# A change to a kernel

A Trainium2 kernel in raw Bass. Each change is traced through the code before it is run; then its result is given, and at the end why.

## The inputs

From the reference program:

~~~python
D_MODEL = 1024
BATCH = 1
SEQ = 256
DEPTH = 2
MLA_HEADS = 8
MLA_NOPE = 64
MLA_ROPE = 32
MLA_V = 64
Q_LORA = 384
KV_LORA = 256
ROPE_BASE = 10000.0
DSA_HEADS = 8
DSA_DIM = 64
IDX_HEADS = 8
IDX_DIM = 32
TOPK_MAX = 256
D_MIX = MLA_HEADS * MLA_V + DSA_HEADS * DSA_DIM
N_EXPERTS = 16
N_GROUPS = 4
EXPERTS_PER_GROUP = N_EXPERTS // N_GROUPS
TOP_K_EXPERTS = 2
GROUP_SCORE_K = 2
D_FF_EXPERT = 512
ALPHA = (2.0 * DEPTH) ** 0.25
BETA = (8.0 * DEPTH) ** -0.25
Q_BLOCK = 128
LN_EPS = 1e-5
RMS_EPS = 1e-6
SPLIT_SIZES = (Q_LORA, KV_LORA, MLA_ROPE, DSA_HEADS * DSA_DIM, DSA_DIM, DSA_DIM,
               IDX_HEADS * IDX_DIM, IDX_DIM, IDX_HEADS)
SPLIT_POINTS = tuple(int(v) for v in np.cumsum(SPLIT_SIZES)[:-1])
IN_COLS = int(sum(SPLIT_SIZES))
DSA_V_START = int(sum(SPLIT_SIZES[:5]))
N_A_LAYERS = DEPTH // 2
N_B_LAYERS = DEPTH - N_A_LAYERS
HG_HEADS = 8
HG_DIM = D_MODEL // HG_HEADS
HG_CHUNK = 32
SW_Q_HEADS = 16
SW_KV_HEADS = 4
SW_WINDOW = 128
REL_BUCKETS = 32
def setup_inputs(seed=0):
    out = dict(first_inputs(seed))
    for name, value in second_inputs(seed + 1).items():
        if name != "x":
            out[name + "_2"] = value
    return out
def setup_inputs(seed=0):
    import zlib
    import numpy as np
    out = dict(_drawn_inputs(seed))
    spreads = {}
    factors = {'q_norm_g': 8.0,
     'kv_norm_g': 8.0,
     'router_bias': 3.987,
     'hgrn_lb_logits_2': 4.801,
     'hgrn_gnorm_w_2': 30.892,
     'swa_sinks_2': 24.175,
     'rel_bias_2': 4.093,
     'ffn_conv_b_2': 8.0}
    for name, (base, spread) in spreads.items():
        noise = np.random.default_rng([zlib.crc32(name.encode()), seed]).standard_normal(out[name].shape)
        drawn = base * np.exp(spread * noise) if base else spread * noise
        out[name] = __import__('jax').numpy.asarray(drawn.astype(out[name].dtype))
    for name, factor in factors.items():
        out[name] = (out[name] * factor).astype(out[name].dtype)
    return out
~~~

## The kernel

This version passes the check below. Parts that the changes do not touch are left out, as marked.

~~~python
from contextlib import ExitStack
import numpy as np
import concourse.bass as bass
from concourse import mybir
from concourse.alu_op_type import AluOpType as ALU
F32 = mybir.dt.float32
F32R = mybir.dt.float32r
I32 = mybir.dt.int32
U32 = mybir.dt.uint32
ACT = mybir.ActivationFunctionType
AX = mybir.AxisListType
P = 128
T = 256
NT = T // P
D = 1024
KD = D // P
DEPTH = 2
# ... lines 18 to 23 left out
QK = NOPE + ROPE
# ... lines 25 to 57 left out
DOWN = GC // 2
IN_UNIT = [0, 10]
# ... lines 60 to 65 left out
        self.place, self.before, self.step, self.turns = place, before, 0, 1
# ... lines 67 to 88 left out
def const_arrays():
# ... lines 90 to 94 left out
    ident = np.eye(P, dtype=np.float32)
    before = np.triu(np.ones((P, P), np.float32), 1)
# ... lines 97 to 266 left out
def build(nc, io, out):
    W, J, freed, order = plan()
    with ExitStack() as ctx:
# ... lines 270 to 272 left out
        def sem(name):
            if name not in sems:
                sems[name] = ctx.enter_context(nc.semaphore(name))
            return sems[name]
# ... lines 277 to 279 left out
        bank = [ctx.enter_context(nc.psum_tensor(f"bank{b}", [P, 512], F32)) for b in range(8)]
# ... lines 281 to 283 left out
        x_high = sb("x_high", [P, KD, T], F32R)
        x_low = sb("x_low", [P, KD, T], F32R)
        w_high = [sb(f"w_high{c}", [P, 2, KD, P], F32R) for c in range(2)]
        w_low = [sb(f"w_low{c}", [P, 2, KD, P], F32R) for c in range(2)]
        x_tok = sb("x_tok", [P, NT, D])
        res = sb("res", [P, NT, D])
        with ExitStack() as routed:
            onehot, tok_high = (routed.enter_context(nc.sbuf_tensor(*n, F32R)) for n in (("onehot", [P, NT, E * CAP]), ("tok_high", [P, NT, D])))
        with ExitStack() as feed:
            g_high, g_low = ([feed.enter_context(nc.sbuf_tensor(f"{n}{c}", [P, 2, T], F32R)) for c in range(2)] for n in ("g_high", "g_low"))
        xT = sb("xT", [P, KD, T])
        ln_gb = sb("ln_gb", [P, 2, D])
        ident = sb("ident", [P, P])
# ... lines 297 to 299 left out
        causal, negdist, before = tables[:, 0:NK], tables[:, NK:2 * NK], tables[:, 2 * NK:2 * NK + P]
# ... lines 301 to 393 left out
        def loaded(eng, name, i=None):
            u = W[name]
            v = 16 * (u.before + 1)
            eng.wait_ge(slot_full[u.place], v if i is None else v + i * (16 * u.step))
            return u
        def reuse(pe, name, i=None):
            u = J[name]
            if u.before > 0:
                pe.wait_ge(bank_free[u.place], at(u, i))
            return bank[u.place]
        def done(ins, name):
            ins.then_inc(bank_full[J[name].place], 1)
        def produced(eng, name, i=None):
            eng.wait_ge(bank_full[J[name].place], at(J[name], i, 1))
            return bank[J[name].place]
        def drained(ins, name):
            ins.then_inc(bank_free[J[name].place], 1)
        def evacuated(eng, name, i=None):
            eng.wait_ge(bank_free[J[name].place], at(J[name], i, 1))
        class Chain:
            def __init__(self, eng, name):
                self.eng, self.sem, self.n, self.base = eng, sem(name), 0, None
            def __call__(self, ins):
                self.n += 1
                ins.then_inc(self.sem, 1)
                self.eng.wait_ge(self.sem, self.n if self.base is None else self.base + self.n)
# ... lines 420 to 492 left out
        def _(sp):
            last, begun = {}, set()
            sp.dma_start(ident[:, :], io["c_ident"]).then_inc(sem("ident_in"), 16)
            for t in range(NT):
                sp.dma_start(x_tok[:, t, :], io["x"][0, P * t:P * (t + 1), :]).then_inc(sem(f"x_in{t}"), 16)
            def stream(name, i=None):
# ... lines 499 to 517 left out
                if name[1] == "f2":
                    for a, b, o, landed in ((C_KR, C_KR + ROPE, 0, sem("kr_in")), (C_IK, IN_COLS, ROPE, slot_full[u.place])):
                        sp.dma_start(slot(u, KD, N_KI)[:, :, o:o + b - a], rows_of(name, io["w_in"][name[0], :, a:b], KD)).then_inc(landed, 16)
# ... lines 521 to 523 left out
            def overflow(l, body):
# ... lines 525 to 534 left out
                for i, n in enumerate(("ln2_g", "ln2_b")):
                    sp.dma_start(ln_gb[:, i, :], io[n][l].unsqueeze(0).to_broadcast([P, D])).then_inc(sem("ln2_rows"), 16)
# ... lines 537 to 554 left out
        def _(pool):
# ... lines 556 to 563 left out
            def norm_rows(k, g, b):
                if k:
                    pool.wait_ge(sem("ln_done"), 2 * k)
                pool.dma_start(ln_gb[:, 0, :], g.unsqueeze(0).to_broadcast([P, D])).then_inc(sem("ln_rows"), 16)
                pool.dma_start(ln_gb[:, 1, :], b.unsqueeze(0).to_broadcast([P, D])).then_inc(sem("ln_rows"), 16)
# ... lines 569 to 571 left out
            pool.dma_start(rbias[:, :], io["router_bias"].unsqueeze(0).to_broadcast([P, E])).then_inc(sem("router_in"), 16)
# ... lines 573 to 589 left out
            pool.dma_start(gnorm[:, :], io["hgrn_gnorm_w_2"].to_broadcast([P, P])).then_inc(sem("gnorm_in"), 16)
            pool.dma_start(sinks[:, 0, :], io["swa_sinks_2"].to_broadcast([P, SWQ])).then_inc(sem("sinks_in"), 16)
# ... lines 592 to 607 left out
            for li, m in enumerate(LEVELS):
                for s in range(2):
# ... lines 610 to 612 left out
                    chain(nc.gpsimd.tensor_tensor(Sd[:, :, 0, :], Sd[:, :, 0, :], Pd[:, :, 1, m - 1:m].to_broadcast([P, nb, m]), ALU.mult))
                    nc.gpsimd.tensor_tensor(Pd[:, :, 1, :], Pd[:, :, 1, :], Pd[:, :, 0, m - 1:m].to_broadcast([P, nb, m]), ALU.mult)\
                        .then_inc(sem("decays"), 1)
            evacuated(pool, (2, "rb"))
            pool.dma_start(skew.rearrange("p (h n) -> h p n", h=SWQ), bias_rows.unsqueeze(1).to_broadcast([SWQ, P, NK])).then_inc(sem("skew_out"), 16)
# ... lines 618 to 627 left out
            nc.gpsimd.tensor_tensor(F["bias"], F["bias"], F["band"].unsqueeze(1).to_broadcast([P, SWQ, NK]), ALU.add).then_inc(sem("bias_ready"), 1)
# ... lines 629 to 633 left out
        def _(act):
            link = Chain(act, "act_chain")
            act.dma_start(rep[:, :, :], io["c_rep"]).then_inc(sem("rep_in"), 16)
            for l in range(DEPTH):
                act.dma_start(gain_rows[5 * l:5 * l + 3, :], io["q_norm_g"][l].rearrange("(a p) -> a p", p=P)).then_inc(sem("gains_in"), 16)
                act.dma_start(gain_rows[5 * l + 3:5 * l + 5, :], io["kv_norm_g"][l].rearrange("(a p) -> a p", p=P)).then_inc(sem("gains_in"), 16)
            def copy(dst, src):
                return nc.scalar.activation(dst, src, ACT.Copy)
            def split_slot(l, name, n):
# ... lines 643 to 664 stand in the diff
                def half(t, g):
                    b = produced(act, (l, f"yxT{t}{g}"))
                    drained(copy(xT[:, 4 * g:4 * g + 4, P * t:P * (t + 1)], b[:, :].rearrange("p (c n) -> p c n", c=4)), (l, f"yxT{t}{g}"))
                std_of(2 * l, 0)
                half(0, 0)
                half(0, 1)
                std_of(2 * l, 1)
# ... lines 672 to 676 left out
            def split_out(l, j):
# ... lines 678 to 681 left out
                copy(ring_half(w_high, j), out_half(l, j)).then_inc(sem("high_ready"), 1)
            def softmax_heads(l, heads, probs, probsT, outT, sink=False):
                for p in range(heads // 2 + 4):
                    if 0 <= p - 4:
                        b = produced(act, (l, f"O{p - 4}"))
                        if l < DEPTH:
# ... lines 688 to 690 left out
                    for k in (2 * p, 2 * p + 1) if p < heads // 2 else ():
# ... lines 692 to 694 left out
                        for t in range(NT):
                            w = probs[:, k % 6, K0[t]:K0[t] + KEYS[t]]
                            last = nc.scalar.activation(w, w, ACT.Exp, bias=negmax[:, k, t:t + 1], scale=-1.0, accum_out=rowsum[:, k, t:t + 1])
# ... lines 698 to 704 stand in the diff
                drained(copy(A["ikdk"][:, 1, :], b[:, T:2 * T]), (l, "ikdk"))
                if l == 0:
                    act.dma_start(causal, io["c_causal"]).then_inc(sem("masks_in"), 16)
# ... lines 708 to 710 left out
                def squares(name, parts):
                    b = produced(act, (l, name))
                    for i, (dst, sq, g) in enumerate(parts):
# ... lines 714 to 719 left out
                _, last = squares("c", [(A["kvaT"][:, 1, :], 4, 4)])
                drained(last, (l, "c"))
                split_slot(l, "a", IN_UNIT[l] + 2)
                b = produced(act, (l, "iq"))
                drained(copy(A["iqT"], b[:, :].rearrange("p (c n) -> p c n", c=2)), (l, "iq"))
                split_slot(l, "b", IN_UNIT[l] + 3)
# ... lines 726 to 733 left out
                _, last = squares("a", [(A["qaT"][:, 0, :], 0, 0), (A["qaT"][:, 1, :], 1, 1)])
# ... lines 735 to 740 left out
                split_slot(l, "d", IN_UNIT[l] + 4)
                _, last = squares("b", [(A["qaT"][:, 2, :], 2, 2), (A["kvaT"][:, 0, :], 3, 3)])
                drained(last, (l, "b"))
                split_slot(l, "e", IN_UNIT[l] + 5)
# ... lines 745 to 747 left out
                for i, n in enumerate("de"):
# ... lines 749 to 752 left out
                for t in range(NT):
                    for h in range(2):
                        b = produced(act, (l, f"q{t}{h}"))
                        from_, to = (x.rearrange("p (j n) -> p j n", n=2 * QK) for x in (b[:, 0:384], A["q_tok"][:, t, 384 * h:384 * (h + 1)]))
                        copy(to[:, :, 0:QK], from_[:, :, 0:QK])
                        copy(to[:, :, QK:QK + ROPE], from_[:, :, QK + NOPE:2 * QK])
                        drained(copy(to[:, :, QK + ROPE:2 * QK], from_[:, :, QK:QK + NOPE]), (l, f"q{t}{h}"))
# ... lines 760 to 822 left out
            transposed_split(None, 0, "in", whole=True)
            for l in range(DEPTH):
                mixer(l)
                norm_and_transposed(l)
                experts(l)
# ... lines 828 to 833 stand in the diff
                def split_rows(n):
                    u = loaded(act, (2, rows_name(n)))
                    for ab in range(2):
                        half = slice(SLOT // 2 * ab, SLOT // 2 * (ab + 1))
                        copy(flat(w_high[n % 2])[:, half], slots[u.place][:, half]).then_inc(sem("high_ready"), 1)
# ... lines 839 to 882 left out
            def split_ffn(l, j, i, c):
                for ab, n in enumerate("ab"):
                    raw = slot(loaded(act, (l, f"F{n}{j}"), i), KD, 256)
                    copy(w_high[c][:, ab, :, :], raw[:, :, P * c:P * (c + 1)]).then_inc(sem("high_ready"), 1)
            def split_down(l, i):
# ... lines 888 to 890 left out
                for k in range(2):
                    half = slice(SLOT // 2 * k, SLOT // 2 * (k + 1))
                    copy(flat(w_high[i % 2])[:, half], slots[u.place][:, half]).then_inc(sem("high_ready"), 1)
# ... lines 894 to 934 left out
            transposed_split(5, 2, "z", whole=True)
# ... lines 936 to 956 left out
            for t in range(NT):
                std_of(7, t)
        @block.vector
        def _(dve):
            link = Chain(dve, "dve_chain")
# ... lines 962 to 972 stand in the diff
                            ins = V.scalar_tensor_tensor(res[:, t, cols], x_tok[:, t, cols], ALPHA, b[:, :], ALU.mult, ALU.add)
                            drained(ins, (l, f"{y}{t}{h}"))
                            evacuated(dve, (l, f"{y}{t}{h}"))
                        last = V.bn_stats(ln_stats[:, t, h, :], res[:, t, cols])
                    link(last)
                    V.bn_aggr(ln_mv[:, t, :], ln_stats[:, t, :, :].rearrange("p a b -> p (a b)")).then_inc(sem("ln_moments"), 1)
                    dve.wait_ge(sem("ln_moments"), 2 * k + t + 1)
                    if k in (1, 3):
                        dve.wait_ge(sem("ln2_rows"), 32 * (k // 2 + 1))
                    else:
                        dve.wait_ge(sem("ln_rows"), 32 * ([0, 2, 4, 5, 6, 7].index(k) + 1))
                    link(V.scalar_tensor_tensor(res[:, t, :], res[:, t, :], ln_mv[:, t, 0:1], ln_gb[:, 0, :], ALU.subtract, ALU.mult))
                    dve.wait_ge(sem("ln_root"), 2 * k + t + 1)
                    link(V.reciprocal(ln_std[:, t:t + 1], ln_std[:, t:t + 1]))
                    for h, ready in enumerate(("ln_half", "ln_done")):
                        cols = slice(512 * h, 512 * (h + 1))
                        V.scalar_tensor_tensor(x_tok[:, t, cols], res[:, t, cols], ln_std[:, t:t + 1], ln_gb[:, 1, cols], ALU.mult, ALU.add)\
                            .then_inc(sem(ready), 1)
# ... lines 991 to 1006 left out
            def copy_probs(l, p, probsT):
                for k in (2 * p, 2 * p + 1):
                    b = produced(dve, (l, f"T{k}"))
# ... lines 1010 to 1017 stand in the diff
                    drained(V.tensor_tensor(x_low[x], b[:, :].rearrange("p (c n) -> p c n", c=4), x_high[x].bitcast(F32), ALU.subtract), (l, f"{y}xT{t}{g}"))
            def low_slot(l, name, n, parts=range(2)):
                raw = slot(W[(l, name)], KD, 256)
                for ab in parts:
# ... lines 1022 to 1029 stand in the diff
                dve.wait_ge(sem("high_ready"), 2 * OUT_UNIT[l] + j + 1)
                V.tensor_tensor(ring_half(w_low, j), out_half(l, j), ring_half(w_high, j).bitcast(F32), ALU.subtract).then_inc(sem("split"), 1)
            def low_mix(l, j):
                b = produced(dve, (l, f"O{j}"))
                dve.wait_ge(sem("mix_high"), HEADS * l + j + 1)
# ... lines 1035 to 1042 stand in the diff
                    dve.wait_ge(sem("masks_in"), 64)
                evacuated(dve, (l, "dviw"))
                for h in range(IDX_HEADS):
# ... lines 1046 to 1060 left out
                low_slot(l, "d", IN_UNIT[l] + 4)
                for _ in range(2):
                    pick()
                low_slot(l, "e", IN_UNIT[l] + 5)
                for _ in range(2):
# ... lines 1066 to 1068 left out
                V.tensor_tensor(A["qaT"], A["qaT"], A["rstd"][:, 0:1, :].to_broadcast([P, 3, T]), ALU.mult).then_inc(sem("latents"), 1)
                V.tensor_tensor(A["kvaT"], A["kvaT"], A["rstd"][:, 1:2, :].to_broadcast([P, 2, T]), ALU.mult).then_inc(sem("latents"), 1)
                half = ROPE // 2
                cos, sin = rope_cs[:, :, 0:half], rope_cs[:, :, half:ROPE]
                kr, first, second = A["krt"], A["rt"][:, 0:2, :], A["rt"][:, 2:4, :]
                V.tensor_tensor(first[:, :, 0:half], kr[:, :, 0:half], cos, ALU.mult)
                V.tensor_tensor(first[:, :, half:ROPE], kr[:, :, 0:half], sin, ALU.mult)
                V.tensor_tensor(second[:, :, 0:half], kr[:, :, half:ROPE], sin, ALU.mult)
                link(V.tensor_tensor(second[:, :, half:ROPE], kr[:, :, half:ROPE], cos, ALU.mult))
                for o in (ROPE, NOPE):
                    V.tensor_tensor(A["kr_tok"][:, :, o:o + half], first[:, :, 0:half], second[:, :, 0:half], ALU.subtract)
                    last = V.tensor_tensor(A["kr_tok"][:, :, o + half:o + ROPE], first[:, :, half:ROPE], second[:, :, half:ROPE], ALU.add)
                last.then_inc(sem("kr_roped"), 1)
                dve.wait_ge(sem("kr_roped"), l + 1)
                for _ in range(4, TOPK // 8):
# ... lines 1084 to 1112 left out
                drained(V.tensor_copy(kT[ROPE:NOPE, :, 1, :], b[ROPE:NOPE, 0:T].unsqueeze(1).to_broadcast([ROPE, HEADS // 2, T])), (l, "krT"))
# ... lines 1114 to 1134 left out
            def route(l):
# ... lines 1136 to 1169 left out
                V.tensor_tensor(gates[:, :, :], gates[:, :, :], wsum[:, :].unsqueeze(2).to_broadcast([P, NT, E]), ALU.mult).then_inc(sem("gates_ready"), 1)
# ... lines 1171 to 1226 left out
                                last = V.tensor_tensor(B["S"][:, t, 0:P].rearrange("p (e s) -> p e s", e=2),
                                                       rank[:, t, two].unsqueeze(2).to_broadcast([P, 2, CAP]),
                                                       pos[:, :].unsqueeze(1).to_broadcast([P, 2, CAP]), ALU.is_equal)
# ... lines 1230 to 1247 left out
                    V.tensor_copy(most[:, 3:4], most[:, 0:1]).then_inc(over(l, "done"), 1)
# ... lines 1249 to 1254 left out
            def recurrent():
# ... lines 1256 to 1264 left out
                V.tensor_tensor(lb[:, 0:2, :], lb[:, 0:2, :], lb[:, 2:3, :].to_broadcast([P, 2, 8]), ALU.subtract).then_inc(sem("lb_shifted"), 1)
# ... lines 1266 to 1272 left out
                def low_rows(n):
                    u = W[(2, rows_name(n))]
                    for ab in range(2):
                        half = slice(SLOT // 2 * ab, SLOT // 2 * (ab + 1))
                        dve.wait_ge(sem("high_ready"), 2 * (HG_UNIT + 8 + n) + ab + 1)
                        V.tensor_tensor(flat(w_low[n % 2])[:, half], slots[u.place][:, half], flat(w_high[n % 2])[:, half].bitcast(F32), ALU.subtract)\
                            .then_inc(sem("split"), 1)
# ... lines 1280 to 1301 left out
                def weigh_gates(h):
# ... lines 1303 to 1306 left out
                    link(V.tensor_tensor(g, g, gnorm[:, :].unsqueeze(1).unsqueeze(1).to_broadcast([P, NT, 4, P]), ALU.mult))
                for li, m in enumerate(LEVELS + [P]):
# ... lines 1309 to 1330 left out
                for t in range(NT):
# ... lines 1332 to 1335 left out
                    for s in range(2):
                        evacuated(dve, (2, f"R{t}{s}"))
                        o = C["O"][:, t, 512 * s:512 * (s + 1)].rearrange("p (h n) -> p h n", n=HG_DIM)
                        V.tensor_tensor(o, o, sums_of(t)[:, 4 * s:4 * s + 4].unsqueeze(2).to_broadcast([P, 4, P]), ALU.mult).then_inc(sem("recur_out"), 1)
                dve.wait_ge(sem("recur_out"), 4)
            def split_ffn(l, j, i, c):
                before_ = 2 * (FFN_UNIT[l] + c + (2 * STEPS - 2 if i is None else 2 * j)) + (0 if i is None else 8 * i)
                for ab, n in enumerate("ab"):
                    raw = slot(W[(l, f"F{n}{j}")], KD, 256)
                    dve.wait_ge(sem("high_ready"), before_ + (ab + 1))
                    V.tensor_tensor(w_low[c][:, ab, :, :], raw[:, :, P * c:P * (c + 1)], w_high[c][:, ab, :, :].bitcast(F32), ALU.subtract)\
                        .then_inc(sem("split"), 1)
            def low_down(l, i):
                raw = slots[W[(l, f"Fw{i}")].place]
                for k in range(2):
                    half = slice(SLOT // 2 * k, SLOT // 2 * (k + 1))
                    dve.wait_ge(sem("high_ready"), 2 * (FFN_UNIT[l] + 2 * STEPS + i) + k + 1)
                    V.tensor_tensor(flat(w_low[i % 2])[:, half], raw[:, half], flat(w_high[i % 2])[:, half].bitcast(F32), ALU.subtract).then_inc(sem("split"), 1)
# ... lines 1354 to 1360 stand in the diff
                    base = (l - 2) * STEPS + (STEPS - 1 if i is None else j)
                    more = 0 if i is None else 2 * i
                    w = F["cws"][:, j % 2, :].rearrange("p (k a c) -> p k a c", k=4, a=2)
                    if i is None:
# ... lines 1365 to 1388 left out
                    for c in range(2):
# ... lines 1390 to 1393 left out
                        if i is None:
# ... lines 1395 to 1404 left out
                step(2, None, None)
                for i in range(2, DOWN):
                    low_down(l, i)
# ... lines 1408 to 1414 stand in the diff
            dve.wait_ge(sem("sinks_in"), 16)
            link(V.tensor_scalar(sinks[:, 1, :], sinks[:, 0, :], -1.0, None, ALU.mult))
            low_tokens(2, "z", 4)
# ... lines 1418 to 1420 left out
            for p in range(SWQ // 2 + 2):
                for k in (2 * p, 2 * p + 1) if p < SWQ // 2 else ():
                    softmax_scores(3, k, G["prob"], SWD ** -0.5, G["bias"][:, k, :], sink=True)
                if 1 <= p <= SWQ // 2:
                    reciprocals(3, p - 1, sink=True)
                if p >= 2:
# ... lines 1427 to 1433 stand in the diff
        def _(pe):
            mm = nc.tensor.matmul
            def product(dst, lhs, rhs, n):
                for c in range(n):
                    last = mm(dst, lhs(c), rhs(c), start=(c == 0), stop=(c == n - 1))
                return last
            def tok(t):
                return slice(P * t, P * (t + 1))
# ... lines 1442 to 1454 stand in the diff
                for p in range(n // 2 + 3):
                    if p < n // 2:
                        bs = [reuse(pe, (l, f"S{2 * p + i}")) for i in range(2)]
                        for t in range(NT):
                            for i in range(2):
                                last = score(2 * p + i, t, bs[i][:, K0[t]:K0[t] + KEYS[t]])
                                if t == NT - 1:
                                    done(last, (l, f"S{2 * p + i}"))
                    if p >= 3:
# ... lines 1464 to 1467 left out
                        for c, t in enumerate((0, 0, 1)):
# ... lines 1469 to 1473 left out
                    if 0 <= p - 2 < n // 2:
                        j = p - 2
                        pe.wait_ge(sem("probs_ready"), pairs_before[l] + j + 1)
                        for k in (2 * j, 2 * j + 1):
                            b = reuse(pe, (l, f"T{k}"))
                            for c in range(3):
                                last = nc.tensor.transpose(b[:, tok(c)], probs[:, k % 6, tok(c)], ident[:, :])
                            done(last, (l, f"T{k}"))
            def project_out(l, y, mixT, names):
# ... lines 1483 to 1490 stand in the diff
            def split_out(l):
                bs = [[reuse(pe, (l, f"y{t}{h}")) for h in range(2)] for t in range(NT)]
                def block(j, t, h):
                    c, dst = slice(512 * h, 512 * (h + 1)), bs[t][h][:, :]
                    high, low = (ring_half(w, j)[:, c] for w in (w_high, w_low))
                    mm(dst, x_high[:, j, tok(t)], high, start=(j == 0), stop=False)
                    mm(dst, x_high[:, j, tok(t)], low, start=False, stop=False)
                    last = mm(dst, x_low[:, j, tok(t)], high, start=False, stop=(j == KD - 1))
                    if j == KD - 1:
                        done(last, (l, f"y{t}{h}"))
                    return last
                def ready(j):
                    evacuated(pe, (l, f"O{j}"))
                    pe.wait_ge(sem("split"), 2 * OUT_UNIT[l] + j + 1)
                for j in range(4):
                    ready(j)
# ... lines 1507 to 1510 left out
                for j, h in ((4, 0), (5, 0), (6, 0), (4, 1), (5, 1), (7, 0), (6, 1), (7, 1)):
                    if h == 0:
                        ready(j)
# ... lines 1514 to 1517 left out
            def split_product(dst, high, low):
                for k in range(KD):
                    mm(dst, high[:, k, :], x_high[:, k, :], start=(k == 0), stop=False)
                    mm(dst, high[:, k, :], x_low[:, k, :], start=False, stop=False)
                    last = mm(dst, low[:, k, :], x_high[:, k, :], start=False, stop=(k == KD - 1))
                return last
            def passes(dst, n, ab, kinds, t=None, first=False, last=False):
                x = slice(0, T) if t is None else tok(t)
                d = dst[:, T * ab:T * (ab + 1)] if t is None else dst[:, T * ab + P * t:T * ab + P * (t + 1)]
                for k in range(KD):
                    for kind in kinds:
                        weight = (w_low if kind == "w" else w_high)[n % 2][:, ab, k, :]
                        ins = mm(d, weight, (x_low if kind == "x" else x_high)[:, k, x], start=(first and k == 0 and kind == "h"),
                                 stop=(last and k == KD - 1 and kind == kinds[-1]))
                return ins
            def transposes_out(l, y):
                for t in range(NT):
                    for g in range(2):
                        evacuated(pe, (l, f"{y}xT{t}{g}"))
            def narrow(l, t):
                pe.wait_ge(sem("x_whole"), 4 * l + 2 * t + 2)
                if t == 0:
                    s2 = slot(loaded(pe, (l, "f2")), KD, N_KI)
                    pe.wait_ge(sem("kr_in"), 16 * (l + 1))
                    b = reuse(pe, (l, "ikdk"))
                else:
                    s2, b = slot(W[(l, "f2")], KD, N_KI), bank[J[(l, "ikdk")].place]
                product(b[0:N_KI, tok(t)], lambda c: s2[:, c, :], lambda c: xT[:, c, tok(t)], KD)
                return b
            def pair(l, name, n):
                b = reuse(pe, (l, name))
                for i in range(2):
                    pe.wait_ge(sem("split"), 2 * n + i + 1)
                    last = split_product(b[:, T * i:T * (i + 1)], w_high[n % 2][:, i, :, :], w_low[n % 2][:, i, :, :])
# ... lines 1552 to 1560 stand in the diff
                pair(l, "iq", IN_UNIT[l] + 1)
                b = reuse(pe, (l, "dviw"))
                evacuated(pe, (l, "ikdk"))
                for t in range(NT):
                    nc.tensor.transpose(b[:, tok(t)], A["ikdk"][:, 1, tok(t)], ident[:, :])
                for t in range(NT):
                    o = T + N_KI * t
                    last = nc.tensor.transpose(b[:, o:o + N_KI], A["ikdk"][0:N_KI, 0, tok(t)], ident[0:N_KI, 0:N_KI])
# ... lines 1569 to 1573 left out
                mm(b[:, 0:T], rep[IK, 0, :], A["ikdk"][IK, 0, :], start=True, stop=True)
                done(mm(b[:, T:2 * T], rep[0:HD, 1, :], A["ikdk"][0:HD, 1, :], start=True, stop=True), (l, "rep"))
                pair(l, "a", IN_UNIT[l] + 2)
# ... lines 1577 to 1584 left out
                pair(l, "b", IN_UNIT[l] + 3)
# ... lines 1586 to 1590 left out
                pair(l, "d", IN_UNIT[l] + 4)
                pair(l, "e", IN_UNIT[l] + 5)
# ... lines 1593 to 1600 left out
                for t in range(NT):
                    last = nc.tensor.transpose(b[0:QK, tok(t)], A["kr_tok"][:, t, :], ident[:, :])
# ... lines 1603 to 1684 left out
            def experts(l):
                def tokens(j, n):
                    b = reuse(pe, (l, f"G{j}{n}"))
                    for i in range(2):
                        parts = [(x, t) for t in range(NT) for x in (tok_high, tok_low)]
# ... lines 1690 to 1693 left out
                def first_tokens():
                    bs = [reuse(pe, (l, f"G0{n}")) for n in range(4)]
                    busy(bs[0], 2)
                    def parts(n, i, some):
# ... lines 1698 to 1721 left out
                def pair(p):
# ... lines 1723 to 1726 left out
                    bs = [reuse(pe, (l, f"Hg{p}")), reuse(pe, (l, f"Hu{p}"))]
# ... lines 1728 to 1762 left out
                    bs = [reuse(pe, (l, f"Y{h}{p}")) for h in range(2)]
# ... lines 1764 to 1824 left out
            def recurrent():
# ... lines 1826 to 1833 left out
                pe.wait_ge(sem("x_high_ready"), 4 * DEPTH + 4)
                for ab in range(2):
                    pe.wait_ge(sem("high_ready"), 2 * n + ab + 1)
                    passes(b, n, ab, "h", first=True)
                    pe.wait_ge(sem("split"), 2 * n + ab + 1)
# ... lines 1839 to 1846 left out
                for li in range(len(LEVELS) + 1):
# ... lines 1848 to 1865 left out
                    high, low = (flat(w[li % 2]).rearrange("p (c n) -> p c n", c=4) for w in (w_high, w_low))
                    for c in range(4):
                        if c % 2 == 0:
                            pe.wait_ge(sem("split"), 2 * (HG_UNIT + 8 + li) + c // 2 + 1)
                        for t in range(NT):
                            dst, k = bank[J[names[t]].place][:, :], 4 * g + c
                            mm(dst, x_high[:, k, tok(t)], high[:, c, :], start=(k == 0), stop=False)
                            mm(dst, x_low[:, k, tok(t)], high[:, c, :], start=False, stop=False)
                            last = mm(dst, x_high[:, k, tok(t)], low[:, c, :], start=False, stop=(k == KD - 1))
                            if k == KD - 1:
# ... lines 1876 to 1897 left out
                def transposed(t):
                    for i in (2 * t, 2 * t + 1):
                        pe.wait_ge(sem("recur_out"), i + 1)
                        b = reuse(pe, (2, f"hoT{i}"))
                        for c in range(4):
                            last = nc.tensor.transpose(b[:, tok(c)], C["O"][:, t, tok(4 * (i % 2) + c)], ident[:, :])
                        done(last, (2, f"hoT{i}"))
                us = [loaded(pe, (2, f"ho{i}")) for i in range(4)]
                transposed(0)
                for t in range(NT):
# ... lines 1908 to 1915 stand in the diff
                        if t == 0 and h == 0:
# ... lines 1917 to 1949 stand in the diff
                        before_ = 2 * (FFN_UNIT[l] + c + (2 * STEPS - 2 if i is None else 2 * j)) + (0 if i is None else 8 * i)
                        b = reuse(pe, (l, f"U{j}{c}"), i)
                        for ab in range(2):
                            pe.wait_ge(sem("split"), before_ + (ab + 1))
                            last = split_product(b[:, T * ab:T * (ab + 1)], w_high[c][:, ab, :, :], w_low[c][:, ab, :, :])
# ... lines 1955 to 1960 left out
                bs = [[reuse(pe, (l, f"z{t}{h}")) for h in range(2)] for t in range(NT)]
                def unit(i, tiles, halves=range(2)):
                    gh, gl = g_high[i % 2], g_low[i % 2]
                    high, low = (flat(w[i % 2]).rearrange("p (k n) -> p k n", k=2) for w in (w_high, w_low))
                    pe.wait_ge(sem("g_low"), (l - 2) * DOWN + i + 1)
                    for k in range(2):
                        first, final = i == 0 and k == 0, i == DOWN - 1 and k == 1
                        pe.wait_ge(sem("split"), 2 * (FFN_UNIT[l] + 2 * STEPS + i) + k + 1)
                        for t in tiles:
                            for h in halves:
                                mm(bs[t][h][:, :], gh[:, k, tok(t)], high[:, k, 512 * h:512 * (h + 1)], start=first, stop=False)
                            for h in halves:
                                mm(bs[t][h][:, :], gh[:, k, tok(t)], low[:, k, 512 * h:512 * (h + 1)], start=False, stop=False)
                            for h in halves:
                                last = mm(bs[t][h][:, :], gl[:, k, tok(t)], high[:, k, 512 * h:512 * (h + 1)], start=False, stop=final)
# ... lines 1976 to 1991 left out
            def values(t):
# ... lines 1993 to 1996 left out
                pe.wait_ge(sem("x_whole"), 4 * DEPTH + 2 * t + 2)
                return product(b[:, T * t:T * (t + 1)], lambda c: xT[:, c, tok(t)], lambda c: slot(u, KD, 256)[:, c, :], KD)
            transpose_tile(2, "z", 0, normed(5))
# ... lines 2000 to 2040 left out
~~~

## The check

Each version is built for the chip and then run in the instruction-level simulator with its race detector on. The run must end, and the outputs must be finite and agree with the reference within bounds. A version can fail by a data race, a semaphore race, a deadlock, NaN or inf, wrong values, a read of memory that it has not written, or a refusal by the build. The simulator fills memory that was never written with NaN and refuses most reads of bytes that still belong to an earlier tile.

## Change 1, to the kernel above

~~~diff
--- before.py
+++ after.py
@@ -643,22 +643,25 @@
                 raw = slot(loaded(act, (l, name)), KD, 256)
                 for ab in range(2):
                     copy(w_high[n % 2][:, ab, :, :], raw[:, :, P * ab:P * (ab + 1)]).then_inc(sem("high_ready"), 1)
-            def split_first(l):
-                for i, name in enumerate(("f1", "c")):
+            def split_first(l, parts=range(2)):
+                for i, name in ((i, ("f1", "c")[i]) for i in parts):
                     copy(w_high[0][:, i, :, :], slot(loaded(act, (l, name)), KD, P)).then_inc(sem("high_ready"), 1)
             def std_of(k, t):
                 act.wait_ge(sem("ln_moments"), 2 * k + t + 1)
                 nc.scalar.activation(ln_std[:, t:t + 1], ln_mv[:, t, 1:2], ACT.Sqrt, bias=eps[:, 0:1]).then_inc(sem("ln_root"), 1)
             def transposed_split(k, l, y, whole=False):
-                for t in range(NT):
-                    if k is not None:
-                        std_of(k, t)
-                    for g in range(2 if whole else 0):
-                        b = produced(act, (l, f"{y}xT{t}{g}"))
-                        copy(xT[:, 4 * g:4 * g + 4, P * t:P * (t + 1)], b[:, :].rearrange("p (c n) -> p c n", c=4)).then_inc(sem("x_whole"), 1)
+                def copies(t, to, ready):
                     for g in range(2):
                         b = produced(act, (l, f"{y}xT{t}{g}"))
-                        copy(x_high[:, 4 * g:4 * g + 4, P * t:P * (t + 1)], b[:, :].rearrange("p (c n) -> p c n", c=4)).then_inc(sem("x_high_ready"), 1)
+                        copy(to[:, 4 * g:4 * g + 4, P * t:P * (t + 1)], b[:, :].rearrange("p (c n) -> p c n", c=4)).then_inc(sem(ready), 1)
+                for t in range(NT):
+                    if k is not None and (t == 0 or not whole):
+                        std_of(k, t)
+                    if whole:
+                        copies(t, xT, "x_whole")
+                    if k is not None and whole and t == 0:
+                        std_of(k, 1)
+                    copies(t, x_high, "x_high_ready")
             def high_rows(t):
                 copy(grouped(tok_high, t), spread(x_tok, t)).then_inc(sem("tok_high"), 1)
             def norm_and_transposed(l):
@@ -698,7 +701,7 @@
                         if k % 2:
                             last.then_inc(sem("exp_done"), 1)
             def mixer(l):
-                split_first(l)
+                split_first(l, [1] if l else range(2))
                 split_slot(l, "iq", IN_UNIT[l] + 1)
                 b = produced(act, (l, "ikdk"))
                 copy(A["ikdk"][0:N_KI, 0, :], b[0:N_KI, 0:T])
@@ -828,6 +831,8 @@
                 overflow(l)
                 if l == DEPTH - 1:
                     split_slot(2, "hq0", HG_UNIT)
+                else:
+                    split_first(l + 1, [0])
                 transposed_split(2 * l + 1, l, "m", whole=l < DEPTH - 1)
             def recurrent():
                 names = [f"h{n}{i}" for n in "qf" for i in range(4)]
@@ -962,11 +967,9 @@
             V = nc.vector
             b = produced(dve, (0, "gains"))
             drained(V.tensor_copy(gains[:, :], b[:, 0:10]), (0, "gains"))
-            def norm(k, l, y, from_psum, low_between=None):
+            def norm(k, l, y, from_psum):
                 for t in range(NT):
                     for h in range(2):
-                        if t and h and low_between is not None:
-                            low_tokens(l, y, low_between, [0])
                         cols = slice(512 * h, 512 * (h + 1))
                         if from_psum:
                             b = produced(dve, (l, f"{y}{t}{h}"))
@@ -1010,8 +1013,8 @@
                     if k >= 4:
                         produced(dve, (l, f"O{k // 2 - 2}"))
                     drained(V.tensor_copy(probsT[:, k % 4, :], b[:, 0:NK]), (l, f"T{k}"))
-            def low_tokens(l, y, times_before, tiles=range(NT)):
-                for n, (t, g) in ((2 * t + g, (t, g)) for t in tiles for g in range(2)):
+            def low_tokens(l, y, times_before):
+                for n, (t, g) in enumerate((t, g) for t in range(NT) for g in range(2)):
                     dve.wait_ge(sem("x_high_ready"), 4 * times_before + n + 1)
                     x = (slice(None), slice(4 * g, 4 * g + 4), slice(P * t, P * (t + 1)))
                     b = produced(dve, (l, f"{y}xT{t}{g}"))
@@ -1022,8 +1025,8 @@
                     dve.wait_ge(sem("high_ready"), 2 * n + ab + 1)
                     V.tensor_tensor(w_low[n % 2][:, ab, :, :], raw[:, :, P * ab:P * (ab + 1)], w_high[n % 2][:, ab, :, :].bitcast(F32), ALU.subtract)\
                         .then_inc(sem("split"), 1)
-            def low_first(l):
-                for i, name in enumerate(("f1", "c")):
+            def low_first(l, parts=range(2)):
+                for i, name in ((i, ("f1", "c")[i]) for i in parts):
                     dve.wait_ge(sem("high_ready"), 2 * IN_UNIT[l] + i + 1)
                     V.tensor_tensor(w_low[0][:, i, :, :], slot(W[(l, name)], KD, P), w_high[0][:, i, :, :].bitcast(F32), ALU.subtract).then_inc(sem("split"), 1)
             def low_out(l, j):
@@ -1035,8 +1038,10 @@
                 drained(V.tensor_tensor(x_low[:, j, :], b[:, 0:T], x_high[:, j, :].bitcast(F32), ALU.subtract), (l, f"O{j}"))
             def mixer(l):
                 work, causal_, iw = A["work"], causal, A["iw"]
+                if l:
+                    low_first(l, [0])
                 low_tokens(*((l - 1, "m") if l else (0, "in")), l)
-                low_first(l)
+                low_first(l, [1] if l else range(2))
                 for n, name in enumerate(("iq", "a", "b")):
                     low_slot(l, name, IN_UNIT[l] + 1 + n)
                 if l == 0:
@@ -1354,7 +1359,7 @@
                 dve.wait_ge(sem("g_high"), (l - 2) * DOWN + i + 1)
                 V.tensor_tensor(g_low[i % 2][:, :, :], F["gT"][:, 2 * i:2 * i + 2, :], g_high[i % 2][:, :, :].bitcast(F32), ALU.subtract).then_inc(sem("g_low"), 1)
             def feed_forward(l):
-                low_tokens(l, "y", 2 * (l - DEPTH) + 3, [1])
+                low_tokens(l, "y", 2 * (l - DEPTH) + 3)
                 evacuated(dve, (l, "cw"))
                 cw = F["cw"].rearrange("p k (a n) -> p k a n", a=2)
                 def step(j, i, following):
@@ -1408,7 +1413,7 @@
             recurrent()
             for c in range(2):
                 split_ffn(2, 0, 0, c)
-            norm(4, 2, "y", True, 3)
+            norm(4, 2, "y", True)
             feed_forward(2)
             names = ["kv0"] + [f"sq{i}" for i in range(4)]
             norm(5, 2, "z", True)
@@ -1427,7 +1432,7 @@
                     copy_probs(3, p - 2, G["probT"])
             for c in range(2):
                 split_ffn(3, 0, 0, c)
-            norm(6, 3, "y", True, 5)
+            norm(6, 3, "y", True)
             feed_forward(3)
             norm(7, 3, "z", True)
         @block.tensor
@@ -1442,13 +1447,19 @@
             def busy(b, n):
                 for _ in range(n):
                     mm(b[:, :], ident[:, :], ident[:, :].unsqueeze(1).to_broadcast([P, 4, P]), start=True, stop=True)
+            FILL = {("m", 0): 12, ("y", 1): 7}
             def transpose_tile(l, y, t, ready):
                 for g in range(2):
+                    b = reuse(pe, (l, f"{y}xT{t}{g}"))
+                    if g == 0:
+                        busy_half(b, FILL.get((y, t), 0))
                     ready(t, g)
-                    b = reuse(pe, (l, f"{y}xT{t}{g}"))
                     for c in range(4):
                         last = nc.tensor.transpose(b[:, P * c:P * (c + 1)], x_tok[:, t, P * (4 * g + c):P * (4 * g + c + 1)], ident[:, :])
                     done(last, (l, f"{y}xT{t}{g}"))
+            def busy_half(b, n):
+                for _ in range(n):
+                    mm(b[:, 0:T], ident[:, :], ident[:, :].unsqueeze(1).to_broadcast([P, 2, P]), start=True, stop=True)
             def normed(k):
                 return lambda t, g: pe.wait_ge(sem(("ln_half", "ln_done")[g]), 2 * k + t + 1)
             def heads(l, n, score, value, probs, probsT):
@@ -1483,8 +1494,6 @@
                 us = [loaded(pe, (l, n)) for n in names]
                 for t in range(NT):
                     for h in range(2):
-                        if t and h:
-                            transpose_tile(l, y, 0, normed(6))
                         b = reuse(pe, (l, f"{y}{t}{h}"))
                         done(product(b[:, :], lambda c: mixT[:, c, tok(t)],
                                      lambda c: slot(us[c // 2], 2, 1024)[:, c % 2, 512 * h:512 * (h + 1)], KD), (l, f"{y}{t}{h}"))
@@ -1552,9 +1561,15 @@
                 done(last, (l, name))
             def mixer(l):
                 b = narrow(l, 1)
+                pe.wait_ge(sem("split"), 2 * IN_UNIT[l] + 1)
+                pe.wait_ge(sem("x_high_ready"), 4 * (l + 1))
+                for k in range(KD):
+                    mm(b[:, T:2 * T], w_high[0][:, 0, k, :], x_high[:, k, :], start=(k == 0), stop=False)
+                    mm(b[:, T:2 * T], w_low[0][:, 0, k, :], x_high[:, k, :], start=False, stop=False)
                 transposes_out(*((l - 1, "m") if l else (0, "in")))
-                pe.wait_ge(sem("split"), 2 * IN_UNIT[l] + 1)
-                done(split_product(b[:, T:2 * T], w_high[0][:, 0, :, :], w_low[0][:, 0, :, :]), (l, "ikdk"))
+                for k in range(KD):
+                    last = mm(b[:, T:2 * T], w_high[0][:, 0, k, :], x_low[:, k, :], start=False, stop=(k == KD - 1))
+                done(last, (l, "ikdk"))
                 b = reuse(pe, (l, "c"))
                 pe.wait_ge(sem("split"), 2 * IN_UNIT[l] + 2)
                 done(split_product(b[:, 0:T], w_high[0][:, 1, :, :], w_low[0][:, 1, :, :]), (l, "c"))
@@ -1908,8 +1923,6 @@
                     for i in (2 * t, 2 * t + 1):
                         evacuated(pe, (2, f"hoT{i}"))
                     for h in range(2):
-                        if t and h:
-                            transpose_tile(2, "y", 0, normed(4))
                         b = reuse(pe, (2, f"y{t}{h}"))
                         done(product(b[:, :], lambda c: C["mixT"][:, c, tok(t)],
                                      lambda c: slot(us[c // 2], 2, 1024)[:, c % 2, 512 * h:512 * (h + 1)], KD), (2, f"y{t}{h}"))
@@ -1917,33 +1930,28 @@
                             transposed(1)
             def next_x(l, y, k):
                 n, before_x = FFN_UNIT[l], 4 * (2 * (l - DEPTH) + 3)
-                bs = [reuse(pe, (l, "U00"), 0)]
-                pe.wait_ge(sem("x_high_ready"), before_x + 2)
-                for g in range(2):
-                    evacuated(pe, (l, f"{y}xT0{g}"))
-                for ab in range(2):
-                    pe.wait_ge(sem("split"), 2 * n + ab + 1)
-                    passes(bs[0], n, ab, "hwx", 0, first=True, last=True)
-                bs.append(reuse(pe, (l, "U01"), 0))
-                pe.wait_ge(sem("split"), 2 * (n + 1) + 1)
-                passes(bs[1], n + 1, 0, "hwx", 0, first=True, last=True)
-                transpose_tile(l, y, 1, normed(k))
-                pe.wait_ge(sem("split"), 2 * (n + 1) + 2)
-                passes(bs[1], n + 1, 1, "hwx", 0, first=True, last=True)
+                for t in range(NT):
+                    transpose_tile(l, y, t, normed(k))
                 b = reuse(pe, (l, "cw"))
                 pe.wait_ge(sem("cw_in"), 48 * (l - 1))
                 for i in range(2):
                     last = nc.tensor.transpose(b[:, 88 * i:88 * (i + 1)], (conv_taps if l == DEPTH else F["cw_rows"])[0:88, i, :], ident[0:88, 0:88])
                 done(last, (l, "cw"))
+                busy_half(b[:, T:2 * T], 1)
+                b = reuse(pe, (l, "U00"), 0)
                 pe.wait_ge(sem("x_high_ready"), before_x + 4)
-                for c in range(2):
-                    for ab in range(2):
-                        passes(bs[c], n + c, ab, "hw", 1, first=True)
-                        if c == 0 and ab == 0:
-                            for g in range(2):
-                                evacuated(pe, (l, f"{y}xT1{g}"))
-                        last = passes(bs[c], n + c, ab, "x", 1, last=True)
-                    done(last, (l, f"U0{c}"))
+                for ab in range(2):
+                    pe.wait_ge(sem("split"), 2 * n + ab + 1)
+                    passes(b, n, ab, "hw", first=True)
+                    if ab == 0:
+                        transposes_out(l, y)
+                    last = passes(b, n, ab, "x", last=True)
+                done(last, (l, "U00"))
+                b = reuse(pe, (l, "U01"), 0)
+                for ab in range(2):
+                    pe.wait_ge(sem("split"), 2 * (n + 1) + ab + 1)
+                    last = split_product(b[:, T * ab:T * (ab + 1)], w_high[1][:, ab, :, :], w_low[1][:, ab, :, :])
+                done(last, (l, "U01"))
             def feed_forward(l):
                 def step(j, i):
                     for c in range(2):
~~~

### Trace

1. The hunks, in order.
- a. ACT: `split_first` takes `parts`. `transposed_split` with `whole` moves `std_of(k, 1)` ahead of the t=0 `x_high` copies (`ln_std`, `ln_root`, `x_whole`, `x_high_ready`).
- b. ACT `mixer(1)` splits only "c".
- c. ACT issues `split_first(1, [0])` after `overflow(0)`: `w_high[0][:, 0]`, `high_ready`, the slot of (1,"f1").
- d. DVE `norm` loses `low_between`; `low_tokens` always covers four parts; `low_first` takes `parts`; `mixer(1)` runs `low_first(1, [0])` first.
- e. DVE callers for layers 2 and 3 are adjusted.
- f. PE `transpose_tile`: `reuse`, then filler matmuls `busy_half`, then `ready`.
- g. PE `project_out` and `recurrent` drop the early transpose of tile 0.
- h. PE `mixer`: the product in `b[:, T:2*T]` of "ikdk" is split around `transposes_out`.
- i. PE `next_x`: both transposes, "cw", `busy_half(b[:, T:2 * T], 1)`, then U00 and U01 over full T.

2. Hunk i, shapes. `b = reuse(pe, (l, "cw"))` is a bank [128, 512]. `b[:, T:2*T]` is [128, 256], columns 256..511. Inside `busy_half`, `b[:, 0:T]` of that slice is the same 256 columns. The moving operand is `ident` broadcast to [128, 2, 128], which is 256 columns. The shapes match, the output is fp32 within one bank, and it covers all 128 partitions.

3. Hunk i, order on the "cw" bank.
- The transposes write columns 0..87 and 88..175. An 88-partition input gives 88 output columns on the partitions set by the input's free size.
- `done(last, (l, "cw"))` attaches `bank_full` +1 to the second transpose.
- The next PE instruction is the filler matmul into columns 256..511 of the same bank. It has no wait before it and carries no increment.
- Does anything else touch the bank at that time? `feed_forward` on DVE has `evacuated(dve, (l, "cw"))`, a wait on `bank_free`. So some other engine reads the bank and drains it, after `produced`, which is met once the second transpose completes.
- The reading instruction is in the lines left out.
- By the `produced`/`drained` protocol its only tie to PE is `bank_full`, and that fires before the filler, since matmuls finish in program order. The filler and the reader are therefore unordered in both directions.

4. Do disjoint columns close step 3? The reader needs columns 0..175 and the filler writes 256..511, so no byte is shared and the data survives. `start=True` clears written-bits, not data, and nothing accumulates there. But the Trainium skill, "PSUM — Partial Sum Buffer", states that two engines on one bank × quadrant at once collide even on disjoint columns, and that guarding goes by bank, not by address. The filler writes all four quadrants, so it meets the reader whichever partitions that uses. No printed line orders the pair. This is a PSUM bank conflict, structurally present at l=2 and again at l=3.

5. The other fillers (hunk f). Here `busy_half(b, FILL…)` follows `reuse`, which waits on `bank_free` for the previous user's drain, and it precedes `done`. At ("m", 0) there are 12 matmuls and at ("y", 1) there are 7, all before the transposes overwrite columns 0..511. The reader waits on `bank_full` from the last transpose, which completes after the fillers. The key ("y", 1) also fires for layers 0 and 1 if they call `transpose_tile` with "y", under the same `reuse` guard. `ident` must be loaded by then: for ("in", t) the count is 0, and later calls follow PE's earlier transposes that read `ident`. Swapping `reuse` ahead of `ready` only reorders two waits on one engine. Closed by the `reuse` wait when `overflow(l)` runs no round.

6. Hunk h, accumulation.
- `narrow(l, 1)` runs its group in `b[0:N_KI, 128:256]` with `start` at c=0 and finishes it.
- The new group starts at k=0 with `start=True` on columns 256..511. It clears the bank's bits only after narrow's groups have ended.
- 16 matmuls follow, then a wait only, then 8 more with `start=False`. No other start lands in that bank in between.
- The terms are high·high, low·high and high·low, as in `split_product`.
- `x_high` is guarded by `x_high_ready >= 4*(l+1)`: "in" gives 4 increments, so l=0 waits for 4. The "m" call of layer 0 brings it to 8 for l=1. This agrees with the passing constant `4 * DEPTH + 4` = 12 after layer 1's "m" call.
- `x_low` is guarded by `transposes_out`, that is DVE's `drained` on the subtract.

7. Hunks b–d, counts. For l=1, `IN_UNIT[1]` = 10. `low_first(1, [0])` waits for `high_ready >= 21` and `[1]` for 22. ACT issues f1, then `transposed_split` (no `high_ready` increment), then c, then iq, so the sequence of increments is unchanged. DVE increments `split` to 21 before `low_tokens` and to 22 after. PE waits for 21, then 22. The counts hold.
Is the earlier write of `w_high[0][:, 0]` ordered after PE's last read in layer 0? That read is `split_out(0)` at the latest among the printed lines. ACT's `norm_and_transposed(0)` waits on `ln_moments`, which DVE raises after the y banks that PE finished there. Whether `experts` or `overflow` use `w_high` is in lines left out. Whether SP streams (1,"f1") without needing ACT's later progress is also left out.

8. Hunk a, cycle test with k=1 or 5, whole. ACT runs `std_of(k,0)`, the xT copies of t=0, then `std_of(k,1)`, which waits on `ln_moments >= 2k+2`. DVE reaches t=1's `bn_aggr` after only `ln_root` for t=0 and the source banks. It no longer waits on `x_high_ready` inside `norm`. The `x_high` copies of t=0 come later but nothing in `norm` needs them. `ln_root` is incremented in order t=0, t=1, once each. With k None, `std_of` is skipped. No cycle forms here.

9. Hunks e, g, i, removed and moved waits.
- DVE `norm(4, 2, "y")` now finishes both tiles. `feed_forward(2)` then waits for `x_high_ready` values 13..16 (`4*3 + n + 1`); for l=3 the values are 21..24.
- PE does all four y products first, then transposes t=0 and t=1 under `normed(k)`.
- If yxT10 reuses the bank of yxT00, its `reuse` needs the DVE drain in `low_tokens` n=0, which comes after `norm` and needs the t=0 copy. That resolves.
- If yxT00 reuses a y bank, `norm` drains it.
- The bank assignment in `plan()` is left out.
- U00: `x_high_ready >= before_x + 4` = 16, `split >= 2n+ab+1`, and `transposes_out` before the "x" pass.
- In `passes`, ab=0 starts at k=0 kind "h" and completes with the "x" pass before ab=1 starts in the same bank. The groups are sequential.
- U01 uses `w_high[1]`, matching `(n+1) % 2` only if n is even. `passes` uses `n % 2`, while ACT's `split_ffn` writes `w_high[c]` and the old code read c=0 through `n % 2`, which forces n even.

10. Weighing. The semaphore counts, the accumulation groups and the wait cycles close on printed lines. The access found open is `busy_half(b[:, T:2 * T], 1)`, issued after `done(last, (l, "cw"))` into a bank already handed to a reader on another engine. Values are unharmed, so it fails only if the check judges PSUM by bank, which it lists among races. The forecast is a bank conflict on the "cw" bank at layer 2. A pass is the second possibility if only overlapping bytes or actual overlap in time are counted.

Verdict before the run: it fails with a data race (chance of passing: 36 in 100).

### Result

The version failed with a data race.

~~~text
PsumBankConflict: PSUM bank conflict (core 0): Activation READ(bank7) and the earlier PE WRITE(bank7) both use PSUM bank 7, partitions 0-31, and nothing orders them: the earlier instruction is PE instruction #3447 and engine Activation is only synchronized with PE instructions through #3446.
Prior Instruction I-10095 :  PE Matmult out=[dt.float32@bank7_set+256:[[512, 128], [1, 256]]] in=[dt.float32@ident_set:[[128, 128], [0, 2], [1, 128]], dt.float32@ident_set:[[128, 128], [1, 128]]] start_tensor_calc=True stop_tensor_calc=True tile_size=(128, 128) tile_position=(0, 0) 
Current Instruction I-2075 : ACT Activation wait:S[bank_full7]>=60 out=[dt.float32@arena_set+7424:[[20480, 128], [1, 176]]] in=[dt.float32@bank7_set:[[512, 128], [1, 176]], 0, 1, 0] func=ActivationFunctionType.Copy  update:S[bank_free7]++1
~~~

## Trying a fix

Steps 3 and 4 found this: PE #3447 is the filler at `bank7` +256, and Activation's 176-column read waits for `bank_full7` >= 60, which covers PE only through #3446. The filler needs a bank that PE still owns; U00's, after its `reuse`, keeps its place.

~~~diff
--- before.py
+++ after.py
@@ -1938,6 +1938,6 @@
                     last = nc.tensor.transpose(b[:, 88 * i:88 * (i + 1)], (conv_taps if l == DEPTH else F["cw_rows"])[0:88, i, :], ident[0:88, 0:88])
                 done(last, (l, "cw"))
-                busy_half(b[:, T:2 * T], 1)
                 b = reuse(pe, (l, "U00"), 0)
+                busy_half(b, 1)
                 pe.wait_ge(sem("x_high_ready"), before_x + 4)
                 for ab in range(2):
~~~

After `reuse`, the U00 bank's earlier reader has drained it, and `done` for U00 comes after the filler, so both sides are ordered at layers 2 and 3. No count changes, and the first "h" matmul of `passes` starts afresh over the filler. The remaining risk is a second fault in the reordered work of layers 2 and 3, which the stop at layer 2 may have hidden; a pass is likelier. Chance of passing: 83 in 100.

The patched version passed the check.

The run confirms that the filler in U00's bank, behind its `reuse`, closes the conflict, and that no second fault showed at layers 2 and 3; the patched version was not run on a chip. This cures the fault and keeps the filler. The filler now stands behind the wait for U00's bank to be free. The other fillers shown already stand between `reuse` and `done`; no hunk was tested alone.

## Why change 1 failed

The deciding rule stands in the Trainium skill, "PSUM — Partial Sum Buffer": two engines on one bank × quadrant at once collide even on disjoint columns. Before the change no filler followed the "cw" transposes, so `done` covered PE's last write there. A chip is exposed too: nothing holds the filler back while ACT reads the bank, and an overlap raises the collision error and can corrupt ACT's read (not run).

The trace in hindsight. Steps 3 and 4 decided it. Step 3 inferred the reader from the protocol, its line being left out; the message shows it to be ACT. Step 10's doubt about byte-level judging is settled: the message reports a shared bank and shared partitions, although the columns differ. Its words "which it lists among races" had no support: the check as printed lists a data race and a semaphore race and states no bank rule. Its claim that counts, groups and cycles "close on printed lines" also says too much, since steps 7 and 9 leave points to lines not shown. Step 8's "only" leaves out the printed `ln2_rows` and `ln_rows` waits that stand in `norm` before the second tile; the patched version keeps them.

Steps 4 and 10 claim "the data survives" and "Values are unharmed": true of the stored bytes, but the PSUM page says colliding readers mostly get wrong data, even on disjoint columns.

Steps 7 and 9 rested on left-out lines (`experts`, `overflow`, SP streaming, `plan()`); the patched version keeps that code and moves only the one filler, and the check raised nothing there.

To carry over. When a matmul is added on PE, a filler included, check that it is ordered against every other engine's access to the same bank and quadrants. In this kernel, when no `overflow` round runs, a place after the bank's `reuse` wait and before the instruction that carries the `bank_full` increment gives that order. Unused columns in quadrants that another engine may be reading are not free.
